# A change to a kernel

A Trainium2 kernel in raw Bass. Each change is traced through the code before it is run; then its result is given, and at the end why.

## The inputs

From the reference program:

~~~python
D_MODEL = 1024
BATCH = 1
SEQ = 512
DEPTH = 1
MIX_WIDTH = D_MODEL
CONV_WIDTH = MIX_WIDTH // 2
CONV_GROUPS = 8
CONV_K = 3
HGRN_WIDTH = MIX_WIDTH - CONV_WIDTH
HGRN_HEAD_DIM = 128
HGRN_HEADS = HGRN_WIDTH // HGRN_HEAD_DIM
CHUNK = 64
IN_COLS = 3 * CONV_WIDTH + 4 * HGRN_WIDTH
N_MEM = 256
MEM_HEADS = 4
MEM_HEAD_DIM = D_MODEL // MEM_HEADS
PEER_HEADS = 8
PEER_N_KEYS = 128
PEER_N_EXPERTS = PEER_N_KEYS * PEER_N_KEYS
PEER_DK = 128
PEER_TOPK = 16
PEER_BLOCK = 128
EPS = 1e-6
kernel_name = "hymba_conv_hgrn2_memxattn_peer"
_drawn_inputs = setup_inputs
def setup_inputs(seed: int = 0) -> dict:
    key = jax.random.key(seed)
    ks = jax.random.split(key, 24)
    f32 = jnp.float32
    L, D = DEPTH, D_MODEL
    def nrm(k, shape, scale):
        return jax.random.normal(k, shape, f32) * scale
    def gain(k, shape):
        return 1.0 + 0.02 * jax.random.normal(k, shape, f32)
    return {
        "x": jax.random.normal(ks[0], (BATCH, SEQ, D), f32),
        "mem": jax.random.normal(ks[1], (BATCH, N_MEM, D), f32),
        "mix_norm_w": gain(ks[2], (L, D)),
        "w_in": nrm(ks[3], (L, D, IN_COLS), D ** -0.5),
        "conv_w": nrm(ks[4], (L, CONV_K, CONV_WIDTH), CONV_K ** -0.5),
        "conv_norm_w": gain(ks[5], (L, CONV_WIDTH)),
        "hgrn_lb_logits": 0.1 * jax.random.normal(ks[6], (L + 1, HGRN_WIDTH), f32),
        "hgrn_norm_w": gain(ks[7], (L, HGRN_WIDTH)),
        "w_out": nrm(ks[8], (L, MIX_WIDTH, D), MIX_WIDTH ** -0.5),
        "xattn_norm_w": gain(ks[9], (L, D)),
        "mem_norm_w": gain(ks[10], (L, D)),
        "wq_mem": nrm(ks[11], (L, D, D), D ** -0.5),
        "wkv_mem": nrm(ks[12], (L, D, 2 * D), D ** -0.5),
        "wo_mem": nrm(ks[13], (L, D, D), D ** -0.5),
        "ffn_norm_w": gain(ks[14], (L, D)),
        "peer_w_query": nrm(ks[15], (L, D, PEER_HEADS * 2 * PEER_DK), D ** -0.5),
        "peer_sub_keys": nrm(ks[16], (L, PEER_HEADS, 2, PEER_N_KEYS, PEER_DK), PEER_DK ** -0.5),
        "peer_down": nrm(ks[17], (L, PEER_N_EXPERTS, D), D ** -0.5),
        "peer_up": nrm(ks[18], (L, PEER_N_EXPERTS, D), 0.5),
        "final_norm_w": gain(ks[19], (D,)),
    }
def setup_inputs(seed=0):
    import zlib
    import numpy as np
    out = dict(_drawn_inputs(seed))
    spreads = {}
    factors = {'hgrn_lb_logits': 4.178,
     'hgrn_norm_w': 3.102,
     'xattn_norm_w': 6.272,
     'mem_norm_w': 5.1,
     'final_norm_w': 8.062,
     'ffn_norm_w': 7.712}
    for name, (base, spread) in spreads.items():
        noise = np.random.default_rng([zlib.crc32(name.encode()), seed]).standard_normal(out[name].shape)
        drawn = base * np.exp(spread * noise) if base else spread * noise
        out[name] = __import__('jax').numpy.asarray(drawn.astype(out[name].dtype))
    for name, factor in factors.items():
        out[name] = (out[name] * factor).astype(out[name].dtype)
    return out
~~~

## The kernel

This version passes the check below. Parts that the changes do not touch are left out, as marked.

~~~python
from contextlib import ExitStack
import concourse.bass as bass
from concourse import mybir
F32 = mybir.dt.float32
F32R = mybir.dt.float32r
U32 = mybir.dt.uint32
ALU = mybir.AluOpType
ACT = mybir.ActivationFunctionType
AX_X = mybir.AxisListType.X
P = 128
D = 1024
KC = D // P
SEQ = 512
NT = SEQ // P
# ... lines 15 to 19 left out
CH = 64
NCH = SEQ // CH
MH = 4
DH = D // MH
PH = 8
NK = 128
TK = 16
NEG = -3.0e38
EPS = 1e-6
RING = 4
FRONT = 84
RAW0, RAW = 68, 16
USED = FRONT + RAW
ST = NT - 1
# ... lines 34 to 41 stand in the diff
HOTS = 3
PER_GROUP = 6
GROUPS = STEPS // PER_GROUP
DURING = AHEAD + PER_GROUP * GROUPS
DCH = DN // CH
# ... lines 47 to 61 stand in the diff
    ctx = ExitStack()
    with ctx:
        def sem(name):
            return ctx.enter_context(nc.semaphore(name))
        KB = 256
        with ExitStack() as over:
            def aliased(name, kb, shape, now):
                if kb > now:
                    over.enter_context(nc.sbuf_tensor(f"pad{kb}", [P, (kb - now) * KB], F32))
                return over.enter_context(nc.sbuf_tensor(name, [P] + shape, F32R))
            w_low = aliased("w_low", 28, [RING, D], 0)
            w_hi = aliased("w_high", 44, [RING, D], 44)
            hT_half = [aliased("hT_high", 60, [KC, SEQ], 60), aliased("hT_low", 76, [KC, SEQ], 76)]
            up_lo = aliased("up_low", 92, [4, D], 92)
            up_hi = aliased("up_high", 140, [4, D], 108)
            wgt_half = [aliased("wgt_high", 172, [4, DN], 156), aliased("wgt_low", 180, [4, DN], 178)]
            memT_half = [aliased("memT_high", 188, [KC, NM], 186), aliased("memT_low", 196, [KC, NM], 196)]
# ... lines 79 to 85 stand in the diff
            a = where[:, int(kb * KB):int(kb * KB) + n]
            if len(dims) == 2:
                return a.rearrange("p (a b) -> p a b", a=dims[0])
            if len(dims) == 3:
                return a.rearrange("p (a b c) -> p a b c", a=dims[0], b=dims[1])
            return a
        x = at(0, NT * D, NT, D)
        vec = at(16, NV)
        ident = at(16.5, P)
        ones = at(17, P)
        iota = at(17.5, P)
# ... lines 97 to 107 left out
        ring = at(28, RING * D, RING, D)
        hn = at(92, NT * D, NT, D)
# ... lines 110 to 120 left out
        S = at(92, HH * NCH * P, HH, NCH, P)
# ... lines 122 to 129 left out
        score = at(140, NT * 16 * NK, NT, 16 * NK)
        keysT = at(172, 16 * NK, 16, NK)
        class TopK:
            def __init__(self, lists, small):
# ... lines 134 to 140 left out
                self.posf = at(small + 4.5, 2 * PH * TK, 2, PH, TK)
                self.ebest = at(small + 5.5, PH * TK, PH, TK)
                self.hk = at(small + 6, 3 * P, 3, P)
        dense_k, sparse_k = TopK(108, 124), TopK(184, 92)
# ... lines 145 to 151 stand in the diff
        rows_b = [at(116 + 4 * j, D) for j in range(RING_B)]
        rows_c = [at(28 + 4 * j, D) if j < 4 else at(60 + 4 * j, D) for j in range(RING_C)]
        h_row = psum[:, 6:8, :].rearrange("p a b -> p (a b)")
        fin_out = at(60, NT * D, NT, D)
        iota_ps = psum[:, 3, 0:P]
# ... lines 157 to 162 stand in the diff
        gates = [at(116 + 6 * q, DCH * GT * CH, DCH, GT * CH) for q in range(4)]
        hidr = at(196, 4 * DN, 4, DN)
        ld_mem, ld_vec, ld_fin, ld_keys = (sem(n) for n in ("ld_mem", "ld_vec", "ld_fin", "ld_keys"))
        ld_x = [sem(f"ld_x{t}") for t in range(NT)]
        wt = [sem(f"weight_slot{s}") for s in range(RING)]
        block_used = sem("block_used")
        high_ready = sem("high_ready")
        low_ready = sem("low_ready")
        ld_ffn, h_row_ready, idx_ready = sem("ld_ffn"), sem("h_row_ready"), sem("idx_ready")
        ld_a = [sem(f"ld_down_rows_a{j}") for j in range(RING_A)]
        ld_b = [sem(f"ld_down_rows_b{j}") for j in range(RING_B)]
        ld_c = [sem(f"ld_up_rows{j}") for j in range(RING_C)]
        dot_done, gel3_ready, sparse_added = sem("dot_done"), sem("gel3_ready"), sem("sparse_added")
        up_high, up_low = sem("up_high"), sem("up_low")
        consts = sem("consts")
        class Norm:
            def __init__(self, name, src, dst, hT, tiles, gain, col, banks):
                self.src, self.dst, self.hT, self.tiles, self.gain, self.col, self.banks = src, dst, hT, tiles, gain, col, banks
                self.root, self.h, self.tr, self.high, self.ready = (
                    sem(f"{name}_{s}") for s in ("root", "h", "transposed", "high", "ready"))
# ... lines 183 to 185 left out
        ffnn = Norm("ffn", x, hn, hT_half, DT, V_FFN, 12, (4, 5, 6, 7))
# ... lines 187 to 189 left out
        bank_free = sem("bank_free")
        i_out, k_out, v_out = sem("i_out"), sem("k_out"), sem("v_out")
        i_done, v_done = sem("i_done"), sem("v_done")
        lb_diff, lb_exp = sem("lb_diff"), sem("lb_exp")
        fg_ready, logf_ready, G_ready, expG_ready, qk_ready = (
            sem(n) for n in ("fg_ready", "logf_ready", "G_ready", "expG_ready", "qk_ready"))
        conv_y, conv_sq, conv_sum, conv_root = (sem(n) for n in ("conv_y", "conv_sq", "conv_sum", "conv_root"))
        a_zero = sem("a_zero")
        ke_tr, ke_out, a_done, a_ready = (sem(n) for n in ("ke_tr", "ke_out", "a_done", "a_ready"))
        u_done, s_ready, o_done, o_sq, o_sum, o_root = (
            sem(n) for n in ("u_done", "s_ready", "o_done", "o_sq", "o_sum", "o_root"))
        mix_done, x_mixed = sem("mix_done"), sem("x_mixed")
        q_out, sc_done, sc_max, sc_exp, p_ready, p_tr, pT_out, ao_done, ao_out = (
            sem(n) for n in ("q_out", "sc_done", "sc_max", "sc_exp", "p_ready", "p_tr", "pT_out", "ao_done", "ao_out"))
        att_done, x_att = sem("att_done"), sem("x_att")
        qp_out, pk_done, pk_out = sem("qp_out"), sem("pk_done"), sem("pk_out")
        qs_out, ks_done, ks_out = sem("qs_out"), sem("ks_done"), sem("ks_out")
# ... lines 207 to 212 stand in the diff
        ld_hid = [sem(f"ld_hid{s}") for s in range(4)]
        hid_stored = [sem(f"hid_stored{s}") for s in range(2)]
        gelu_out, w_raw, w_high, w_ready, up_done, out_done, x_added = (
            sem(n) for n in ("gelu_out", "w_raw", "w_high", "w_ready", "up_done", "out_done", "x_added"))
        ao_high, y_ready = sem("ao_high"), sem("y_ready")
        fin_root, fin_y, out_stored = (sem(n) for n in ("fin_root", "fin_y", "out_stored"))
        dve_step, act_step, pool_step = sem("dve_step"), sem("act_step"), sem("pool_step")
        class Steps:
            def __init__(self, eng, own):
                self.eng, self.own, self.n = eng, own, 0
            def put(self, ins):
                ins.then_inc(self.own, 1)
                self.n += 1
            def end(self):
                self.eng.wait_ge(self.own, self.n)
# ... lines 228 to 232 left out
        def _(sp):
            def load_block(b, s):
                sp.dma_start(ring[:, s, :], front_w[bass.ds(b, 1)].rearrange("b p n -> (b p) n")).then_inc(wt[s], 16)
            def load_down(i, s):
                sp.dma_start(ring[:, s, :], down_in[bass.ds(i, 1)].rearrange("b p n -> (b p) n")).then_inc(wt[s], 16)
            for s in range(RING):
                sp.wait_ge(ld_x[1 + 2 * (s // 2)], 16)
                load_block(s, s)
            sp.dma_start(mem, mem_in.rearrange("(t p) d -> p t d", p=P)).then_inc(ld_mem, 16)
            sp.dma_start(fin_w, final_in.to_broadcast([P, D])).then_inc(ld_fin, 16)
            with sp.Fori(1, FRONT // RING) as r:
                for s in range(RING):
                    sp.wait_ge(block_used, r * RING + (s + 1 - RING))
                    load_block(r * RING + s, s)
            with sp.Fori(FRONT // RING, USED // RING) as r:
                for s in range(RING):
                    sp.wait_ge(block_used, r * RING + (s + 1 - RING))
                    load_block(r * RING + (s - RAW), s)
            with sp.Fori(0, NK // RING) as r:
                for s in range(RING):
                    sp.wait_ge(block_used, r * RING + (USED + s + 1 - RING))
                    load_down(r * RING + s, s)
            def load_up(i, s):
                sp.dma_start(uraw[:, s, :], up_in[bass.ds(i, 1)].rearrange("b p n -> (b p) n")).then_inc(ld_up[s], 16)
# ... lines 257 to 263 stand in the diff
            for u in range(4):
# ... lines 265 to 271 stand in the diff
                sp.wait_ge(hid_stored[s], 16 * (SPILL // 2))
            for u in range(4, KEEP):
                if u % 4 == 0:
                    if u > 4:
                        sp.wait_ge(w_raw, u - 4)
                    load_gates(block_of(u + 2 * GT), (u // 4 + 2) % 4)
                sp.wait_ge(up_done, u - 3)
                load_up(block_of(u), u % 4)
            def next_block(u, i, s, quad=True):
                if s % 4 == 0 and quad:
                    sp.wait_ge(w_raw, u - 4)
                    load_gates(i + 2 * GT, (s // 4 + 2) % 4)
                sp.wait_ge(w_raw, u - 3)
                load_hid(i, s % 4)
                sp.wait_ge(up_done, u - 3)
# ... lines 287 to 292 left out
            for n, t in enumerate(TILES_LAST):
                sp.wait_ge(fin_y, n + 1)
                sp.dma_start(out[t * P:(t + 1) * P, :], fin_out[:, t, :]).then_inc(out_stored, 16)
            sp.wait_ge(out_stored, 16 * NT)
        @block.gpsimd
        def _(pool):
# ... lines 299 to 321 left out
            def down_row(k):
                if k < DOTS_A:
                    slot, landed, ring, ahead = k % RING_A, ld_a, rows_a, RING_A
                else:
# ... lines 326 to 333 stand in the diff
                low(FRONT + i, i % 4)
                if i == FIRST_GATHER:
                    pool.wait_ge(idx_ready, 1)
                    while k < RING_A:
                        down_row(k)
                        k += 1
# ... lines 340 to 357 stand in the diff
                if k >= RING_C:
                    pool.wait_ge(sparse_added, k - RING_C + 1)
                nc.gpsimd.indirect_dma_start(rows_c[k % RING_C], None, up_rows,
                                             bass.IndirectOffsetOnAxis(idx3[:, k:k + 1].bitcast(U32), 0))\
                    .then_inc(ld_c[k % RING_C], 16)
        @block.scalar
        def _(act):
# ... lines 365 to 367 left out
            act.sem_inc(bank_free, 4)
            act.sem_inc(gelu_out, 2)
            act.sem_inc(gate_out, 3)
# ... lines 371 to 374 left out
            def root(u, t, n):
# ... lines 376 to 378 left out
                nc.scalar.activation(rs[:, cols], ms[:, cols], ACT.Exp, scale=-0.5).then_inc(u.root, 1)
# ... lines 380 to 385 left out
            def norm_high(u, chunks=range(KC)):
                for k in chunks:
                    act.wait_ge(u.tr, k + 1)
                    nc.scalar.activation(u.hT[0][:, k, 0:u.tiles * P], psum[:, u.banks[k % 4], 0:u.tiles * P], ACT.Copy,
                                         scale=vec[:, u.gain + k:u.gain + k + 1]).then_inc(u.high, 1)
            def high(b, s, landed):
                act.wait_ge(wt[s], landed)
                nc.scalar.activation(w_hi[:, s, :], ring[:, s, :], ACT.Copy).then_inc(high_ready, 1)
# ... lines 394 to 505 left out
            def attention_exp(h):
                act.wait_ge(sc_max, h + 1)
                for t in range(NT):
                    bank = 2 * ((h + 1) % 2) + t // 2
                    nc.scalar.activation(prob[:, h % 2, t, :], psum[:, bank, (t % 2) * NM:(t % 2 + 1) * NM], ACT.Exp,
                                         scale=DH ** -0.5, bias=nmx[:, 4 * (h % 2) + t:4 * (h % 2) + t + 1],
                                         accum_out=den[:, 4 * (h % 2) + t:4 * (h % 2) + t + 1]).then_inc(sc_exp, 1)
            attention_exp(0)
            for h in range(MH):
# ... lines 515 to 519 left out
                for c in range(2):
                    act.wait_ge(ao_done, 2 * h + c + 1)
                    nc.scalar.activation(hT_half[0][:, 2 * h + c, :], psum[:, 6 + c, :], ACT.Copy).then_inc(ao_high, 1)
            act.dma_start(keysT, keys_in).then_inc(ld_keys, 16)
            act.dma_start(ffn_row, ffn_in.to_broadcast([P, D])).then_inc(ld_ffn, 16)
# ... lines 525 to 531 left out
            for k in range(KC):
                act.wait_ge(ffns.tr, k // 4 + 1)
                nc.scalar.activation(hT_s[:, k, :], psum[:, k // 4, k % 4 * P:(k % 4 + 1) * P], ACT.Copy,
                                     scale=vec[:, V_FFN + k:V_FFN + k + 1]).then_inc(ffns.ready, 1)
# ... lines 536 to 539 left out
            def sparse_query_out(g):
                act.wait_ge(block_used, RAW0 + 4 * g + 4)
                nc.scalar.activation(qpT_s[:, 4 * g:4 * g + 4, :], psum[:, 2 + g % 2, :].rearrange("p (a b) -> p a b", a=4),
                                     ACT.Copy).then_inc(qs_out, 1)
            sparse_query_out(0)
            sparse_query_out(1)
            norm_high(ffnn, range(0, 4))
            sparse_query_out(2)
            norm_high(ffnn, range(4, KC))
# ... lines 549 to 554 stand in the diff
                act.wait_ge(block_used, used)
                nc.scalar.activation(qpT[:, bass.ds(j, 1), :], psum[:, 4 + s:5 + s, 0:DN], ACT.Copy).then_inc(qp_out, 1)
            query_out(0, 0, 16 * (FRONT // 4 + 1), FRONT + 1)
            for g in range(4):
                act.wait_ge(ks_done, g + 1)
                nc.scalar.activation(score[:, ST, g * 512:(g + 1) * 512], psum[:, g % 3, :], ACT.Copy).then_inc(ks_out, 1)
# ... lines 561 to 565 left out
            for j in range(12, 16):
                query_out(j, j % 4, 16 * ((FRONT + j + 2) // 4 + 1), FRONT + j + 1)
                if j == 13:
                    act.wait_ge(best_ready, 1)
                    nc.scalar.activation(sparse_k.ebest, sparse_k.ebest, ACT.Exp).then_inc(e_ready, 1)
# ... lines 571 to 573 left out
                    .then_inc(pk_out, 1)
            def early(i, s, landed, used, slot_free, done):
                act.wait_ge(block_used, used - 2)
                high(None, (s + 2) % 4, landed)
# ... lines 578 to 584 stand in the diff
            def early_at(i):
                early(i, i % 4, 16 * ((USED + i + 2) // 4 + 1), USED + i + 1, 16 * (i // 2) if i > 1 else None, i + 3)
            def early_tiles(i0, i1):
                with act.Fori(i0 // 4, i1 // 4) as r:
# ... lines 589 to 594 stand in the diff
                early_tiles(TURN_AT[n - 1] if n else 4, EXP_AT[n])
# ... lines 596 to 607 stand in the diff
                    act.wait_ge(gate_done, m + 1)
                    nc.scalar.activation(
                        stage[:, c % 2, :, m % 16 * 4:(m % 16 + 1) * 4],
                        psum[:, m % 3, :].rearrange("p (n i) -> p i n", n=4), ACT.Copy).then_inc(gate_out, 1)
                if k == CH // TB - 1:
# ... lines 613 to 633 stand in the diff
                weight_high(s, s)
            with act.Fori(1, NK // 4) as r:
                for s in range(4):
                    act.wait_ge(up_done, r * 4 + (s - 3))
# ... lines 638 to 640 left out
            for n, t in enumerate(TILES_LAST):
                if t == ST:
                    act.wait_ge(sparse_added, SLOTS)
# ... lines 644 to 647 left out
                nc.scalar.activation(rs[:, t:t + 1], ms[:, t:t + 1], ACT.Exp, scale=-0.5).then_inc(fin_root, 1)
        @block.vector
        def _(dve):
# ... lines 651 to 714 left out
            def states(h):
                dve.wait_ge(u_done, h + 1)
                for n in range(NCH - 1):
# ... lines 718 to 720 left out
                    else:
                        ins = nc.vector.scalar_tensor_tensor(S[:, h, n + 1, :], S[:, h, n, :], decay[:, h, n:n + 1], u,
# ... lines 723 to 779 left out
            def attended(h):
                for c in range(2):
                    dve.wait_ge(ao_high, 2 * h + c + 1)
                    nc.vector.tensor_tensor(hT_half[1][:, 2 * h + c, :], psum[:, 6 + c, :],
                                            hT_half[0][:, 2 * h + c, :].bitcast(F32), ALU.subtract).then_inc(ao_out, 1)
# ... lines 785 to 802 left out
            def dots(first, count):
                for k in range(first, first + count):
                    if k < DOTS_A:
                        slot, landed, ring, n = k % RING_A, ld_a, rows_a, k // RING_A
# ... lines 807 to 814 stand in the diff
                    step.put(nc.vector.max(vals[:, 0:8], values))
                k = dots(k, between[0])
                step.end()
# ... lines 818 to 824 left out
                k = dots(k, between[2])
                step.end()
                for values, vals, index in lists:
                    step.put(nc.vector.max_index(index[:, 8:16], vals[:, 8:16], values))
# ... lines 829 to 835 stand in the diff
                half = u.top.rearrange("p (h q) k -> p h q k", q=2)
                step(nc.vector.tensor_tensor(
                    u.cand.rearrange("p h (a b) -> p h a b", a=TK),
                    half[:, :, 0, :].rearrange("p h (a b) -> p h a b", b=1).to_broadcast([P, PH, TK, TK]),
                    half[:, :, 1, :].rearrange("p h (a b) -> p h a b", a=1).to_broadcast([P, PH, TK, TK]), ALU.add))
                k = top16([(u.cand[:, h, :], u.best[:, h, :], u.pos[:, h, :].bitcast(U32)) for h in range(PH)], k, between_cand)
                nc.vector.tensor_tensor(u.ebest, u.best, u.best[:, :, 0:1].to_broadcast([P, PH, TK]), ALU.subtract)\
                    .then_inc(best_ready, 1)
                step(nc.vector.tensor_scalar(u.posd.bitcast(U32), u.pos.bitcast(U32), 4, None, ALU.logical_shift_right))
                step(nc.vector.tensor_copy(u.posf[:, 0], u.posd.bitcast(U32)))
                step(nc.vector.tensor_scalar(u.posd.bitcast(U32), u.pos.bitcast(U32), TK - 1, None, ALU.bitwise_and))
                step(nc.vector.tensor_copy(u.posf[:, 1], u.posd.bitcast(U32)))
                halff = topf.rearrange("p (h q) k -> p h q k", q=2)
                if hk_free:
                    dve.wait_ge(hk_tr, hk_free)
                for q in range(2):
                    step.put(nc.vector.tensor_tensor(
                        u.onehot.rearrange("p h (k a) -> p (h k) a", a=TK),
                        u.posf[:, q].rearrange("p h (k b) -> p (h k) b", b=1).to_broadcast([P, PH * TK, TK]),
                        iota_ps[:, 0:TK].rearrange("p (b a) -> p b a", b=1).to_broadcast([P, PH * TK, TK]), ALU.is_equal))
                    k = dots(k, 1 if between_hot > 3 * q else 0)
                    step.end()
                    step.put(nc.vector.tensor_tensor(
                        u.onehot.rearrange("p h (k a) -> p h k a", a=TK),
                        u.onehot.rearrange("p h (k a) -> p h k a", a=TK),
# ... lines 861 to 867 stand in the diff
                return k
            def gates_of(u, dst, exps):
                dve.wait_ge(e_ready, exps)
                step(nc.vector.tensor_reduce(esum[:, 0:PH], u.ebest, AX_X, ALU.add))
                step(nc.vector.reciprocal(esum[:, 8:16], esum[:, 0:8]))
                return nc.vector.tensor_tensor(dst.rearrange("p (h k) -> p h k", k=TK), u.ebest,
                                               esum[:, 8:16].rearrange("p (h k) -> p h k", k=1).to_broadcast([P, PH, TK]),
                                               ALU.mult)
# ... lines 876 to 912 stand in the diff
                                        ALU.subtract).then_inc(up_low, 1)
            def sparse_up(k, s, landed, added):
                dve.wait_ge(ld_c[s], landed)
                if added is not None:
                    dve.wait_ge(sparse_added, added)
                nc.vector.scalar_tensor_tensor(x[:, ST, :], rows_c[s], w3[:, bass.ds(k, 1)], x[:, ST, :],
                                               ALU.mult, ALU.add).then_inc(sparse_added, 1)
            def weigh(i, s, quad, gate_landed, landed, kept_hid=None):
                dve.wait_ge(ld_gate[quad], gate_landed)
                if kept_hid is None:
                    dve.wait_ge(ld_hid[s % 4], landed)
                else:
                    dve.wait_ge(gelu_out, landed)
                nc.vector.tensor_tensor(
                    wraw[:, s % 4, :].rearrange("p (c n) -> p c n", n=CH),
                    (hidr[:, s % 4, :] if kept_hid is None else kept_hid).rearrange("p (c n) -> p c n", n=CH),
                    gates[quad][:, :, (s % 4) * CH:(s % 4 + 1) * CH], ALU.mult).then_inc(w_raw, 1)
# ... lines 930 to 967 left out
        def _(pe):
# ... lines 969 to 990 left out
            def columns(b, s, rhs, n, bank):
                pe.wait_ge(low_ready, b + 1)
                for k in range(KC):
                    ins = three(psum[:, bank, 0:n], [w[:, s % 4, k * P:(k + 1) * P] for w in w_half],
                                [r[:, k, 0:n] for r in rhs], k == 0, k == KC - 1)
                ins.then_inc(block_used, 1)
# ... lines 997 to 1007 left out
            def rows(b, lhs, banks, k0, tile_done=None, order=None):
# ... lines 1009 to 1142 left out
            def scores(h):
# ... lines 1144 to 1195 left out
            pe.wait_ge(ffnn.ready, KC)
# ... lines 1197 to 1213 left out
            for c in range(4 * DT):
# ... lines 1215 to 1217 left out
                    pe.wait_ge(pk_out, c - 1 if c >= 10 else c - 3)
                for hp in range(4 * g, 4 * g + 4):
                    ins = nc.tensor.matmul(psum[:, PB[c], hp % 4 * NK:(hp % 4 + 1) * NK], qpT[:, hp, t * P:(t + 1) * P],
                                           keysT[:, hp, :], start=True, stop=True)
# ... lines 1222 to 1230 stand in the diff
                        ins = nc.tensor.matmul(psum[:, (2 * h + m) % 3, j % 4 * P:(j % 4 + 1) * P],
                                               hot[:, h % HOTS, 1, j * P:(j + 1) * P], hot[:, h % HOTS, 0, j * P:(j + 1) * P],
                                               start=True, stop=True)
                    ins.then_inc(gate_done, 1)
            def second_product(i, s, first=False, last=False):
                pe.wait_ge(up_low, i + 1)
                pe.wait_ge(w_ready, i + 1)
                for o in range(2 * DT):
                    if first and o in (4, 5):
                        pe.wait_ge(gelu_out, NK - 1 + o - 4 + 1)
                    ins = three(psum[:, o, :], [w[:, s, (o // 2) * P:(o // 2 + 1) * P] for w in wgt_half],
                                [u[:, s, (o % 2) * 512:(o % 2 + 1) * 512] for u in up_half], first, last)
                    if last:
                        ins.then_inc(out_done, 1)
# ... lines 1245 to 1264 stand in the diff
            pe.wait_ge(gate_out, 2 * STEPS + 3)
            second_product(0, 0, first=True)
            for s in range(1, 4):
# ... lines 1268 to 1273 left out
def kernel(**inputs):
# ... lines 1275 to 1298 left out
    arrays = {
# ... lines 1300 to 1302 left out
        "down_in": down, "down_rows": i["peer_down"][0], "up_in": i["peer_up"][0].reshape(NK, P, D)}
    arrays = {k: np.ascontiguousarray(v) for k, v in arrays.items()}
    nc = bacc.Bacc("TRN2", target_bir_lowering=False, num_devices=1)
# ... lines 1306 to 1312 stand in the diff
~~~

## The check

Each version is built for the chip and then run in the instruction-level simulator with its race detector on. The run must end, and the outputs must be finite and agree with the reference within bounds. A version can fail by a data race, a semaphore race, a deadlock, NaN or inf, wrong values, a read of memory that it has not written, or a refusal by the build. The simulator fills memory that was never written with NaN and refuses most reads of bytes that still belong to an earlier tile.

## Change 1, to the kernel above

~~~diff
--- before.py
+++ after.py
@@ -34,8 +34,9 @@
 DT = NT - 1
 DN = DT * P
 TILES_LAST = (ST, 0, 1, 2)
-EXP_AT = (16, 36, 56)
-TURN_AT = (20, 40, 60)
+CHOSEN = (DT - 1, 0, 1)
+EXP_AT = (16, 40, 64)
+TURN_AT = (24, 48, 68)
 AHEAD = TURN_AT[-1]
 TB = 8
 STEPS = DN // TB
@@ -47,15 +48,37 @@
 GT = 4
 SLOTS = PH * TK
 RING_A, RING_B, RING_C = 5, 4, 8
-DOTS_SCORES = ((2, 2, 2, 2),) * 3
-DOTS_CAND = (1, 1, 1, 1)
-DOTS_HOT = (6, 6, 6)
-DOTS_A = 54
-DOTS_STEP = (2, 1, 2, 1, 2, 1)
-DOTS_B = GROUPS * sum(DOTS_STEP)
+EDGE = 32
+PARTS = P // EDGE
+EDGE_SLOTS = SLOTS // PARTS
+DE = DN - EDGE
+E0 = P - EDGE
+ROWS = SLOTS + EDGE_SLOTS
+DOTS_SCORES = (3, 2, 2, 2)
+DOTS_CAND = (1, 1, 1, 2)
+DOTS_HOT = 6
+DOTS_CHOICES = 60
+DOTS_A = 65
+DOTS_STEP = (2, 1, 2, 1, 2, 2)
+FIRST_EDGE = 32
+TAIL = 3
+TAIL_STEPS = DE // TB
+EDGE_GELU, EDGE_GATE, EDGE_TURN = 16, 19, 24
 FIRST_GATHER = 0
 KEEP = 16
 SPILL = NK - KEEP
+def row_stream():
+    stream, own, edge = [], 0, 0
+    for k in range(ROWS):
+        if edge < EDGE_SLOTS and k >= FIRST_EDGE and (k % 2 == 0 or k >= DOTS_A):
+            stream.append((True, edge))
+            edge += 1
+        else:
+            stream.append((False, own))
+            own += 1
+    return stream
+STREAM = row_stream()
+EDGE_DONE = max(k for k in range(ROWS) if STREAM[k][0]) + 1
 V_MIX, V_CONV, V_HGRN, V_LB0, V_LB1, V_ATT, V_MEM, V_FFN, V_CW = 0, 8, 12, 16, 20, 24, 32, 40, 48
 NV = V_CW + 3 * CC
 def build(nc, x_in, mem_in, vecs_in, final_in, ffn_in, front_w, keys_in, down_in, down_rows, up_in, out, gate_dram, hid_dram):
@@ -79,7 +102,7 @@
             w_half, up_half = (w_hi, w_low), (up_hi, up_lo)
         kept = ctx.enter_context(nc.sbuf_tensor("kept", [P, 44 * KB], F32))
         ctx.enter_context(nc.sbuf_tensor("under_w", [P, 16 * KB], F32))
-        arena = ctx.enter_context(nc.sbuf_tensor("arena", [P, 146 * KB], F32))
+        arena = ctx.enter_context(nc.sbuf_tensor("arena", [P, 37776], F32))
         psum = ctx.enter_context(nc.psum_tensor("psum", [P, 8, 512], F32))
         def at(kb, n, *dims):
             where, kb = (kept, kb) if kb < 44 else (arena, kb - 60)
@@ -145,7 +168,14 @@
         hk = dense_k.hk
         esum = at(27.75, 16)
         hkT = at(132, 3 * DN, 3, DN)
-        hid = [at(138, DN), at(204, DN)]
+        hk_last = at(136.5, 3 * P, 3, P)
+        hid = [at(138, DE), at(204, DE)]
+        idx_last = at(139.5, SLOTS)
+        edge_idx, edge_dot, edge_gel = (at(206 + 0.125 * j, EDGE_SLOTS) for j in range(3))
+        edge_back = at(206.5, SLOTS)
+        edge_h = at(60, KC * SEQ, KC, SEQ)[:, :, DN:SEQ]
+        tail_neg = at(207, DN // TB * TAIL, DN // TB, TAIL)
+        tail_off = at(26, TAIL * P, TAIL, P)
         idx3, gate3, dot3, gel3, w3 = (at(23.5 + 0.5 * j, SLOTS) for j in range(5))
         ffn_row = at(180, D)
         rows_a = [at(184 + 4 * j, D) for j in range(RING_A)]
@@ -157,6 +187,7 @@
         topf = psum[:, 1, 0:16 * TK].rearrange("p (a b) -> p a b", a=16)
         hot = at(92, HOTS * 2 * TB * P, HOTS, 2, TB * P)
         stage = at(140, 2 * P * CH, 2, P, CH)
+        hid_ones = [at(156, 10 * DN, 10, DN), at(186, 6 * DN, 6, DN), at(196, 4 * DN, 4, DN)]
         hid_kept = [at(156 + 1.5 * j if j < 10 else 186 + 1.5 * (j - 10), DN) for j in range(KEEP)]
         uraw = at(92, 4 * D, 4, D)
         wraw = at(108, 4 * DN, 4, DN)
@@ -207,6 +238,7 @@
         best_ready, e_ready, hk_ready, hk_tr, hkT_out = (
             sem(n) for n in ("best_ready", "e_ready", "hk_ready", "hk_tr", "hkT_out"))
         hot_ready, gate_done, gate_out = (sem(n) for n in ("hot_ready", "gate_done", "gate_out"))
+        hot_tail, edge_moved = sem("hot_tail"), sem("edge_moved")
         stored = [sem(f"gates_stored{s}") for s in range(2)]
         ld_up = [sem(f"ld_up{s}") for s in range(4)]
         ld_gate = [sem(f"ld_gate{s}") for s in range(4)]
@@ -257,7 +289,7 @@
             def load_gates(i, s):
                 sp.dma_start(gates[s], gate_dram[:, :, bass.ds(i * CH, GT * CH)]).then_inc(ld_gate[s], 16)
             def load_hid(i, s):
-                sp.dma_start(hidr[:, s, :], hid_dram[bass.ds(i, 1)].rearrange("b p n -> (b p) n")).then_inc(ld_hid[s], 16)
+                sp.dma_start(hidr[:, s, 0:DE], hid_dram[bass.ds(i, 1)].rearrange("b p n -> (b p) n")).then_inc(ld_hid[s], 16)
             def block_of(u):
                 return u + SPILL if u < KEEP else u - KEEP
             sp.wait_ge(gate_done, 2 * STEPS)
@@ -265,7 +297,7 @@
                 load_up(block_of(u), u)
             for s in range(2):
                 sp.wait_ge(stored[s], 16 * (DCH // 2))
-            sp.wait_ge(dot_done, SLOTS)
+            sp.wait_ge(dot_done, ROWS)
             for q in range(3):
                 load_gates(block_of(q * GT), q)
             for s in range(2):
@@ -326,8 +358,11 @@
                     slot, landed, ring, ahead = (k - DOTS_A) % RING_B, ld_b, rows_b, RING_B
                 if k - ahead >= (0 if k < DOTS_A else DOTS_A):
                     pool.wait_ge(dot_done, k - ahead + 1)
-                nc.gpsimd.indirect_dma_start(ring[slot], None, down_rows,
-                                             bass.IndirectOffsetOnAxis(idx3[:, k:k + 1].bitcast(U32), 0))\
+                edge, j = STREAM[k]
+                if edge and j == 0:
+                    pool.wait_ge(edge_moved, 2 * 16 * PARTS)
+                nc.gpsimd.indirect_dma_start(ring[slot], None, down_rows, bass.IndirectOffsetOnAxis(
+                    (edge_idx if edge else idx3)[:, j:j + 1].bitcast(U32), 0))\
                     .then_inc(landed[slot], 16)
             k = 0
             for i in range(AHEAD + 2):
@@ -340,18 +375,18 @@
                 while k < DOTS_A and i > FIRST_GATHER and (k - RING_A) * (AHEAD - 4 - FIRST_GATHER) < (i - FIRST_GATHER - 1) * (DOTS_A - RING_A):
                     down_row(k)
                     k += 1
-            pool.wait_ge(hk_ready, DT)
-            pool.wait_ge(hk_tr, DT)
+            pool.wait_ge(hk_ready, DT - 1)
+            pool.wait_ge(hk_tr, DT - 1)
             while k < DOTS_A + RING_B:
                 down_row(k)
                 k += 1
             for i in range(AHEAD + 2, NK):
                 low(FRONT + i, i % 4)
                 for _ in range(DOTS_STEP[i % PER_GROUP] if i < DURING else 2):
-                    if k < SLOTS:
+                    if k < ROWS:
                         down_row(k)
                         k += 1
-            assert k == SLOTS
+            assert k == ROWS
             up_rows = up_in.rearrange("b p n -> (b p) n")
             pool.wait_ge(block_used, USED + NK)
             for k in range(SLOTS):
@@ -549,6 +584,10 @@
             for s in range(2):
                 high(None, s, 16 * (FRONT // 4 + 1))
             sparse_query_out(3)
+            act.wait_ge(ffnn.h, DT)
+            for q in range(PARTS):
+                act.dma_start(edge_h[q * EDGE:(q + 1) * EDGE], hn[E0:P, DT - 1, :].rearrange("p (k n) -> p k n", k=KC))\
+                    .then_inc(edge_moved, 16)
             def query_out(j, s, landed, used):
                 act.wait_ge(block_used, used - 2)
                 high(None, (s + 2) % 4, landed)
@@ -578,7 +617,7 @@
                 act.wait_ge(block_used, used)
                 if slot_free is not None:
                     act.wait_ge(hid_stored[s % 2], slot_free)
-                nc.scalar.activation(hid[s % 2], psum[:, 4 + s % 2, 0:DN], ACT.Gelu).then_inc(gelu_out, 1)
+                nc.scalar.activation(hid[s % 2], psum[:, 4 + s % 2, 0:DE], ACT.Gelu).then_inc(gelu_out, 1)
                 act.wait_ge(gelu_out, done)
                 act.dma_start(hid_dram[bass.ds(i, 1)].rearrange("b p n -> (b p) n"), hid[s % 2])\
                     .then_inc(hid_stored[s % 2], 16)
@@ -589,6 +628,13 @@
                     for s in range(4):
                         early(r * 4 + s, s, r * 16 + 16 * ((USED + s + 2) // 4 + 1), r * 4 + (USED + s + 1),
                               r * 32 + 16 * (s // 2), r * 4 + (s + 3))
+            def turned_out(t, turned):
+                rows = turned.rearrange("p (a b) -> p a b", a=3)
+                step.put(nc.scalar.activation(tail_neg[:, t * P // TB:(t + 1) * P // TB, :],
+                                              rows[:, 2, :].rearrange("p (g e) -> p g e", e=TB)[:, :, TB - TAIL:TB],
+                                              ACT.Copy, scale=-1.0))
+                step.end()
+                nc.scalar.activation(hkT[:, :, t * P:(t + 1) * P], rows, ACT.Copy).then_inc(hkT_out, 1)
             for i in range(4):
                 early_at(i)
             for n in range(DT):
@@ -596,12 +642,60 @@
                 act.wait_ge(best_ready, n + 2)
                 nc.scalar.activation(dense_k.ebest, dense_k.ebest, ACT.Exp).then_inc(e_ready, 1)
                 early_tiles(EXP_AT[n], TURN_AT[n])
-                act.wait_ge(hk_tr, n + 1)
-                nc.scalar.activation(hkT[:, :, n * P:(n + 1) * P], psum[:, 0, 0:3 * P].rearrange("p (a b) -> p a b", a=3), ACT.Copy)\
-                    .then_inc(hkT_out, 1)
+                if n == 0:
+                    act.wait_ge(idx_ready, 2)
+                    for q in range(PARTS):
+                        act.dma_start(edge_idx[q * EDGE:(q + 1) * EDGE, :],
+                                      idx_last[E0:P, q * EDGE_SLOTS:(q + 1) * EDGE_SLOTS]).then_inc(edge_moved, 16)
+                else:
+                    act.wait_ge(hk_tr, n)
+                    turned_out(CHOSEN[n], psum[:, 0, 0:3 * P])
+            def hot_tails(n, s):
+                if n:
+                    act.wait_ge(hot_tail, n)
+                step.end()
+                for e in range(TAIL):
+                    t = n * TB + TB - TAIL + e
+                    step.put(nc.scalar.activation(tail_off[:, e, :], iota, ACT.Abs, scale=-1.0, bias=hkT[:, 1, t:t + 1]))
+                step.end()
+                for e in range(TAIL):
+                    j = TB - TAIL + e
+                    t = n * TB + j
+                    ins = nc.scalar.activation(hot[:, s, 1, j * P:(j + 1) * P], tail_off[:, e, :], ACT.Relu,
+                                               scale=tail_neg[:, n, e:e + 1], bias=hkT[:, 2, t:t + 1])
+                    if e < TAIL - 1:
+                        step.put(ins)
+                ins.then_inc(hot_tail, 1)
+            def keep(i):
+                j = i - SPILL
+                if j == 0:
+                    act.wait_ge(stored[0], 16 * (DCH // 2))
+                if j == 10:
+                    act.wait_ge(stored[1], 16 * (DCH // 2))
+                if i + 2 < NK:
+                    act.wait_ge(block_used, USED + i - 1)
+                    high(None, (i + 2) % 4, 16 * ((USED + i + 2) // 4 + 1))
+                act.wait_ge(block_used, USED + i + 1)
+                nc.scalar.activation(hid_kept[j][:, 0:DE], psum[:, 4 + i % 2, 0:DE], ACT.Gelu).then_inc(gelu_out, 1)
+            act.wait_ge(hkT_out, DT - 1)
+            for n in range(HOTS):
+                hot_tails(n, n)
             for n in range(STEPS):
                 c, k = n // (CH // TB), n % (CH // TB)
-                early_at(AHEAD + n)
+                if n == EDGE_GELU:
+                    act.wait_ge(dot_done, EDGE_DONE)
+                    step(nc.scalar.activation(edge_gel, edge_dot, ACT.Gelu))
+                    for q in range(PARTS):
+                        act.dma_start(edge_back[E0:P, q * EDGE_SLOTS:(q + 1) * EDGE_SLOTS],
+                                      edge_gel[q * EDGE:(q + 1) * EDGE, :]).then_inc(edge_moved, 16)
+                if n == EDGE_TURN:
+                    act.wait_ge(hk_tr, DT)
+                    turned_out(CHOSEN[0], psum[:, 0, 0:3 * P])
+                    act.wait_ge(hkT_out, DT)
+                if AHEAD + n < SPILL:
+                    early_at(AHEAD + n)
+                else:
+                    keep(AHEAD + n)
                 if k == 0 and c >= 2:
                     act.wait_ge(stored[c % 2], 16 * (c // 2))
                 for m in (2 * n, 2 * n + 1):
@@ -613,21 +707,15 @@
                     act.wait_ge(gate_out, 2 * (n + 1) + 3)
                     act.dma_start(gate_dram[:, c, :], stage[:, c % 2].rearrange("p i n -> p (i n)"))\
                         .then_inc(stored[c % 2], 16)
-            early_tiles(DURING, SPILL)
-            for j in range(KEEP):
-                i = SPILL + j
-                if j == 0:
-                    act.wait_ge(stored[0], 16 * (DCH // 2))
-                if j == 10:
-                    act.wait_ge(stored[1], 16 * (DCH // 2))
-                if i + 2 < NK:
-                    act.wait_ge(block_used, USED + i - 1)
-                    high(None, (i + 2) % 4, 16 * ((USED + i + 2) // 4 + 1))
-                act.wait_ge(block_used, USED + i + 1)
-                nc.scalar.activation(hid_kept[j], psum[:, 4 + i % 2, 0:DN], ACT.Gelu).then_inc(gelu_out, 1)
+                if n + HOTS < TAIL_STEPS:
+                    hot_tails(n + HOTS, n % HOTS)
+                elif n + HOTS == TAIL_STEPS:
+                    act.sem_inc(hot_tail, STEPS - TAIL_STEPS)
+            for i in range(max(DURING, SPILL), NK):
+                keep(i)
                 if i >= NK - 3:
                     high_up(i - NK + 3, i - NK + 3, 16)
-            act.wait_ge(dot_done, SLOTS)
+            act.wait_ge(dot_done, ROWS)
             nc.scalar.activation(gel3, dot3, ACT.Gelu).then_inc(gel3_ready, 1)
             high_up(3, 3, 16)
             for s in range(4):
@@ -807,8 +895,15 @@
                     else:
                         slot, landed, ring, n = (k - DOTS_A) % RING_B, ld_b, rows_b, (k - DOTS_A) // RING_B
                     dve.wait_ge(landed[slot], 16 * (n + 1))
-                    nc.vector.tensor_tensor_reduce(ring[slot], ring[slot], h_row, 1.0, 0.0, ALU.mult, ALU.add,
-                                                   dot3[:, k:k + 1]).then_inc(dot_done, 1)
+                    edge, j = STREAM[k]
+                    if edge:
+                        row = ring[slot].rearrange("p (k n) -> p k n", k=KC)
+                        ins = nc.vector.tensor_tensor_reduce(row, row, edge_h, 1.0, 0.0, ALU.mult, ALU.add,
+                                                             edge_dot[:, j:j + 1])
+                    else:
+                        ins = nc.vector.tensor_tensor_reduce(ring[slot], ring[slot], h_row, 1.0, 0.0, ALU.mult, ALU.add,
+                                                             dot3[:, j:j + 1])
+                    ins.then_inc(dot_done, 1)
                 return first + count
             def top16(lists, k, between):
                 for values, vals, index in lists:
@@ -829,7 +924,7 @@
                 k = dots(k, between[3])
                 step.end()
                 return k
-            def choose(scores, u, k, between_scores, between_cand, between_hot, hk_free):
+            def choose(scores, u, k, between_scores, between_cand, between_hot, hk, hk_free):
                 k = top16([(scores[:, j * NK:(j + 1) * NK], u.top[:, j, :], u.topi[:, j, :].bitcast(U32)) for j in range(16)],
                           k, between_scores)
                 step(nc.vector.tensor_copy(topf, u.topi.bitcast(U32)))
@@ -861,7 +956,7 @@
                         halff[:, :, q, :].rearrange("p h (b a) -> p h b a", b=1).to_broadcast([P, PH, TK, TK]), ALU.mult))
                     k = dots(k, 1 if between_hot > 3 * q + 1 else 0)
                     step.end()
-                    step.put(nc.vector.tensor_reduce(u.hk[:, q, :], u.onehot.rearrange("p h (k a) -> p (h k) a", a=TK),
+                    step.put(nc.vector.tensor_reduce(hk[:, q, :], u.onehot.rearrange("p h (k a) -> p (h k) a", a=TK),
                                                      AX_X, ALU.add))
                     k = dots(k, 1 if between_hot > 3 * q + 2 else 0)
                     step.end()
@@ -876,37 +971,55 @@
             dve.wait_ge(qs_out, 4)
             step(nc.vector.tensor_copy(iota_ps, iota))
             dve.wait_ge(ks_out, 4)
-            choose(score[:, ST, :], sparse_k, 0, (0, 0, 0, 0), (0, 0, 0, 0), 0, 0)
+            choose(score[:, ST, :], sparse_k, 0, (0, 0, 0, 0), (0, 0, 0, 0), 0, sparse_k.hk, 0)
             nc.vector.scalar_tensor_tensor(idx3.bitcast(U32), sparse_k.hk[:, 0, :], float(NK), sparse_k.hk[:, 1, :],
                                            ALU.mult, ALU.add).then_inc(idx_ready, 1)
             step(gates_of(sparse_k, gate3, 1))
             dve.wait_ge(ld_ffn, 16)
             dve.wait_ge(qp_out, 16)
             step(nc.vector.tensor_tensor(h_row, hn[:, ST, :], ffn_row, ALU.mult))
+            dve.wait_ge(edge_moved, 16 * PARTS)
+            step(nc.vector.tensor_tensor(edge_h, edge_h, ffn_row.rearrange("p (k n) -> p k n", k=KC), ALU.mult))
             dve.wait_ge(pk_out, 4 * DT)
             kd = 0
-            for n in range(DT):
-                kd = choose(score[:, n, :], dense_k, kd, DOTS_SCORES[n], DOTS_CAND, DOTS_HOT[n], n)
-                gates_of(dense_k, hk[:, 2, :], n + 2).then_inc(hk_ready, 1)
-            assert kd == DOTS_A
+            for n, t in enumerate(CHOSEN):
+                kd = choose(score[:, t, :], dense_k, kd, DOTS_SCORES, DOTS_CAND, DOTS_HOT, hk if n else hk_last, max(n - 1, 0))
+                if n:
+                    gates_of(dense_k, hk[:, 2, :], n + 2).then_inc(hk_ready, 1)
+                else:
+                    nc.vector.scalar_tensor_tensor(idx_last.bitcast(U32), hk_last[:, 0, :], float(NK), hk_last[:, 1, :],
+                                                   ALU.mult, ALU.add).then_inc(idx_ready, 1)
+                    step(gates_of(dense_k, hk_last[:, 2, :], n + 2))
+            assert kd == DOTS_CHOICES
+            kd = dots(kd, DOTS_A - DOTS_CHOICES)
             def hots(n, s):
                 nc.vector.tensor_tensor(
                     hot[:, s, 0, :].rearrange("p (n j) -> p n j", n=TB),
                     hkT[:, 0, n * TB:(n + 1) * TB].rearrange("p (n j) -> p n j", j=1).to_broadcast([P, TB, P]),
                     iota_ps.rearrange("p (n j) -> p n j", n=1).to_broadcast([P, TB, P]),
                     ALU.is_equal)
-                for j in range(n * TB, (n + 1) * TB):
+                for j in range(n * TB, (n + 1) * TB - (TAIL if n < TAIL_STEPS else 0)):
                     ins = nc.vector.tensor_scalar(hot[:, s, 1, j % TB * P:(j % TB + 1) * P], iota_ps, hkT[:, 1, j:j + 1],
                                                   hkT[:, 2, j:j + 1], ALU.is_equal, ALU.mult)
                 ins.then_inc(hot_ready, 1)
             for n in range(STEPS):
                 if n == 0:
+                    dve.wait_ge(hkT_out, DT - 1)
+                if n == EDGE_GATE:
+                    dve.wait_ge(edge_moved, 3 * 16 * PARTS)
+                    nc.vector.tensor_tensor(hk_last[E0:P, 2, :], hk_last[E0:P, 2, :], edge_back[E0:P, :], ALU.mult)\
+                        .then_inc(hk_ready, 1)
+                if n == CHOSEN[0] * P // TB:
                     dve.wait_ge(hkT_out, DT)
                 if n >= HOTS:
                     dve.wait_ge(gate_done, 2 * (n + 1 - HOTS))
                 hots(n, n % HOTS)
                 kd = dots(kd, DOTS_STEP[n % PER_GROUP])
-            kd = dots(kd, SLOTS - kd)
+            kd = dots(kd, ROWS - kd)
+            for s in range(2):
+                dve.wait_ge(stored[s], 16 * (DCH // 2))
+            for ones_of in hid_ones:
+                step(nc.vector.memset(ones_of[:, :, DE:DN], 1.0))
             def low_up(i, s):
                 dve.wait_ge(up_high, i + 1)
                 nc.vector.tensor_tensor(up_lo[:, s, :], uraw[:, s, :], up_hi[:, s, :].bitcast(F32),
@@ -1222,9 +1335,10 @@
                 ins.then_inc(pk_done, 1)
             def first_product(i, s):
                 pe.wait_ge(gelu_out, i + 1)
-                columns(i + FRONT, s, hT_half, DN, 4 + s % 2)
+                columns(i + FRONT, s, hT_half, DE, 4 + s % 2)
             def gate_step(n, h):
                 pe.wait_ge(hot_ready, n + 1)
+                pe.wait_ge(hot_tail, n + 1)
                 for m in range(2):
                     pe.wait_ge(gate_out, n * 2 + (m + 1))
                     for j in range(4 * m, 4 * m + 4):
@@ -1245,20 +1359,30 @@
                 if not last:
                     ins.then_inc(up_done, 1)
             pe.wait_ge(pk_out, 8)
-            for n in range(DT):
-                with pe.Fori(TURN_AT[n - 1] // 4 if n else 0, TURN_AT[n] // 4) as r:
-                    for s in range(4):
-                        first_product(r * 4 + s, s)
-                pe.wait_ge(hk_ready, n + 1)
-                if n:
-                    pe.wait_ge(hkT_out, n)
+            def turn_chosen(n, where):
+                pe.wait_ge(hk_ready, n)
                 for j in range(3):
-                    ins = nc.tensor.transpose(psum[:, 0, j * P:(j + 1) * P], hk[:, j, :], ident)
+                    ins = nc.tensor.transpose(psum[:, 0, j * P:(j + 1) * P], where[:, j, :], ident)
                 ins.then_inc(hk_tr, 1)
-            with pe.Fori(0, STEPS // 12) as r:
-                for h in range(12):
-                    first_product(r * 12 + (AHEAD + h), h % 4)
-                    gate_step(r * 12 + h, h)
+            with pe.Fori(0, TURN_AT[1] // 4) as r:
+                for s in range(4):
+                    first_product(r * 4 + s, s)
+            turn_chosen(1, hk)
+            with pe.Fori(TURN_AT[1] // 4, TURN_AT[2] // 4) as r:
+                for s in range(4):
+                    first_product(r * 4 + s, s)
+            pe.wait_ge(hkT_out, 1)
+            turn_chosen(2, hk)
+            for half in range(2):
+                if half:
+                    pe.wait_ge(gate_out, 2 * EDGE_TURN + 1)
+                    turn_chosen(3, hk_last)
+                with pe.Fori(half * EDGE_TURN // 12, (half + 1) * EDGE_TURN // 12) as r:
+                    for h in range(12):
+                        first_product(r * 12 + (AHEAD + h), h % 4)
+                        if half and h == 0:
+                            pe.wait_ge(hkT_out, DT)
+                        gate_step(r * 12 + h, h)
             with pe.Fori(DURING // 4, NK // 4) as r:
                 for s in range(4):
                     first_product(r * 4 + s, s)
@@ -1306,7 +1430,7 @@
     args = [nc.dram_tensor(k, v.shape, mybir.dt.from_np(v.dtype), kind="ExternalInput").ap() for k, v in arrays.items()]
     args.append(nc.dram_tensor("out", (SEQ, D), F32, kind="ExternalOutput").ap())
     args.append(nc.dram_tensor("gate_dram", (P, DCH, NK * CH), F32, kind="Internal").ap())
-    args.append(nc.dram_tensor("hid_dram", (NK, P, DN), F32, kind="Internal").ap())
+    args.append(nc.dram_tensor("hid_dram", (NK, P, DE), F32, kind="Internal").ap())
     build(nc, *args)
     r = run_bass_kernel_spmd(nc, [arrays], core_ids=[0])
     return r.results[0]["out"].reshape(1, SEQ, D)
~~~

### Trace

1. Hunks in order.
 - Constants: CHOSEN=(2,0,1), EXP_AT/TURN_AT, EDGE=32, DE=352, ROWS=160, STREAM, dot counts.
 - Arena becomes 37776 floats.
 - New buffers: `hk_last`, `idx_last`, `edge_*`, `tail_neg`, `tail_off`, `hid_ones`. New semaphores: `hot_tail`, `edge_moved`.
 - SP: `load_hid` moves DE columns and waits for `dot_done` ROWS.
 - Pool: gathers follow STREAM.
 - ACT: edge DMAs, `turned_out`, `hot_tails`, and `keep` inside the step loop.
 - DVE: edge dots, reordered choices, shortened `hots`, memsets of ones.
 - PE: products over DE columns, `turn_chosen`, split gate loop. `hid_dram` shrinks to DE.

2. Space. `tail_neg` starts at (207-60)*256=37632 and holds 48*3=144 floats, ending at 37776, exactly the arena. The total is 44+16 KiB plus 151104 bytes, which is 212544 bytes. The Trainium skill gives about 208 KiB usable per partition, 212992 bytes. It fits by a few hundred bytes, and the aliased tensors printed end at 204 KiB.

3. Overlaps, in KiB.
 - `hkT` 132–136.5, `hk_last` 136.5–138, `hid[0]` 138–139.375, `idx_last` 139.5–140, score and stage from 140.
 - `hid[1]` 204–205.375, edge_idx/dot/gel 206–206.375, `edge_back` 206.5–207.
 - `tail_off` 26–27.5 lies between `w3` (ends 26) and `esum` (27.75). Some neighbours are left out.
 - `gates[3]` 134–140 reuses `hk_last` and `idx_last`. Their last readers precede `gate_done` and `dot_done`, on which SP waits.

4. `edge_h` is columns 384:512 of the high hT. Could a reader still want the old bytes? ACT issues the DMA after `act.wait_ge(ffnn.h, DT)` and after `sparse_query_out(3)`, which waits for the last sparse query block. The dense products read only `0:n` with n at most 384. The source `hn[96:128, 2]` lies in 100–104, while the printed part of sparse_k's small area ends at 99.5. `hot` overwrites the source only after DVE's wait on `edge_moved` 64. Every partition of `edge_h` is filled before the multiply.

5. Could different increments meet one `edge_moved` wait? Batch one ends at 64. Batch two is issued after `idx_ready` 2, which DVE raises after its wait for 64. Batch three follows `dot_done` 80, which needs gathers behind Pool's wait for 128. So 64, 128 and 192 each name one batch, and all four DMAs must be complete.

6. STREAM: edges at k=32,34,…,64 make 17, then k=65..79 make 15, total 32, so EDGE_DONE=80. The remaining 128 fill `dot3`. Each choice takes 9+5+6=20 dots, so 60, then 5 more reach DOTS_A=65.

7. Deadlock at the first edge gather? k=32 needs 27*64 < (i-1)*60, so i=30. `low(30)` precedes it; block 30's high part comes from ACT's `early(28)`, after the index DMAs issued at tile 24. ACT's wait for `idx_ready` 2 there needs dots 0..19; gather 19 is issued at i=16. Second choice: `best_ready` 3 needs dot 33, gathered at i=31, while ACT stands at tile 40. Third: dot 53 is gathered at i=53, with ACT at 64. Pool's k=45 needs dot 40, which needs `e_ready` 3, raised at tile 40, and it is issued at i=44, when block 41 has long been lowered. No cycle.

8. Ring B. Pool waits for `hk_ready` and `hk_tr` 2; `hk_tr` 2 comes after PE's 68 products, 0 to 67. `rows_b` covers `hk` at 130, already transposed. Pool reaches k=69, adds 77 over i=70..115 to reach 146, then twos up to 160: the assertion holds. Finishing i=70+m needs at most DVE step m+1, which needs gate steps to m-2, hence products to 66+m. Their low parts exist.

9. Edge gate chain. kd=80 follows DVE step 8. ACT at n=16 waits for it and sends `edge_back`; DVE at n=19 waits for 192 and multiplies `hk_last[96:128]`. Both SBUF inputs start in one quadrant, as the Trainium skill asks of VectorE. Hots 15 precede step 19, so ACT can reach n=16.

10. `turn_chosen(3)` writes bank 0. Its last gate user before step 24 is index 45, whose evacuation brings `gate_out` to 3+46=49, the value waited for. PE then waits for `hkT_out` 3 before gate index 48, again bank 0. ACT at n=24 waits for `hk_tr` 3. DVE needs tile 2 only at n=32, `hot_tails` only after n=29. Product 92 can run first because block 92's high part came at `early(90)`.

11. Tail columns. `hot_tails` writes the last 3 of 8 blocks, DVE the first 5. The reuse of slot n%3 follows ACT's `gate_done` waits for step n. `tail_off` is reused after the own wait on `hot_tail`. The value is relu(gate - gate*|i-key|): gate at zero distance, else at most 0. It needs gate ≥ 0, true for softmax gates; the signed edge tokens are steps 44..47, left whole to DVE.

12. `act.sem_inc(hot_tail, 4)` runs at n=41 on the sequencer. Could it pass the Relu of `hot_tails(43)`? Between them `early_at(109)` issues a Gelu and waits with `act.wait_ge(gelu_out, done)`. The ScalarE queue is strict FIFO, so the earlier Relu is finished. The total becomes 48, matching the last PE wait.

13. `keep` in the loop: i=112 at n=44. `stored[0]` 48 counts c=0,2,4, and c=4 is sent at n=39. `hid_kept[0..3]` 156–162 lies in stage half 0 (140–172), while c=5 writes half 1 (172–204). No cycle, no overwrite. The removed `early_tiles(116,112)` would have no tiles to cover; the final loop resumes at 116.

14. Columns 352:384 of `hidr` and `hid_kept` were never loaded now: are they read unwritten? `hid_ones` covers 156, 186 and 196 with exact strides, and memsets them to 1.0 on DVE after both `stored` waits, before any weighing. ACT Gelu and SP loads write only `0:DE`. The edge weight is gate*gelu times 1, as intended.

15. Index mapping: partition q*32+e, column j is token 96+e, slot q*32+j; `edge_back` inverts it. CHOSEN order and `hkT` columns agree: turn 1 is tile 0, turn 2 tile 1, turn 3 tile 2. `hk` is rewritten at n=2 only after `hk_tr` 1.

16. The riskiest new access is the bank 0 transpose among gate steps, closed by `pe.wait_ge(gate_out, 2 * EDGE_TURN + 1)` and the `hkT_out` wait after it. The tight SBUF sum and the unseen neighbours of `tail_off` remain the residual risk. No fault follows from the printed lines; a pass is forecast.

Verdict before the run: it passes the check (chance of passing: 82 in 100).

### Result

The version passed the check. It also gave the right result on a Trainium2 chip.

## Why change 1 passed

A near version failed with a data race:

~~~text
PsumBankConflict: PSUM bank conflict (core 0): PE WRITE(psum) and the earlier DVE READ(psum) both use PSUM bank 3, partitions 0-31, and nothing orders them: the earlier instruction is DVE instruction #1117 and engine PE is only synchronized with DVE instructions through #1107.
[cut]
~~~

From that version to this one (the hunks that bear on the fault; 3 others are left out):

~~~diff
--- before.py
+++ after.py
@@ -690,5 +691,5 @@
                 if n == EDGE_TURN:
                     act.wait_ge(hk_tr, DT)
-                    turned_out(CHOSEN[0], psum[:, 3, P:4 * P])
+                    turned_out(CHOSEN[0], psum[:, 0, 0:3 * P])
                     act.wait_ge(hkT_out, DT)
                 if AHEAD + n < SPILL:
@@ -1357,24 +1360,27 @@
                     ins.then_inc(up_done, 1)
             pe.wait_ge(pk_out, 8)
-            def turn_chosen(n, where, bank, col):
+            def turn_chosen(n, where):
                 pe.wait_ge(hk_ready, n)
                 for j in range(3):
-                    ins = nc.tensor.transpose(psum[:, bank, col + j * P:col + (j + 1) * P], where[:, j, :], ident)
+                    ins = nc.tensor.transpose(psum[:, 0, j * P:(j + 1) * P], where[:, j, :], ident)
                 ins.then_inc(hk_tr, 1)
             with pe.Fori(0, TURN_AT[1] // 4) as r:
                 for s in range(4):
                     first_product(r * 4 + s, s)
-            turn_chosen(1, hk, 0, 0)
+            turn_chosen(1, hk)
             with pe.Fori(TURN_AT[1] // 4, TURN_AT[2] // 4) as r:
                 for s in range(4):
                     first_product(r * 4 + s, s)
             pe.wait_ge(hkT_out, 1)
-            turn_chosen(2, hk, 0, 0)
+            turn_chosen(2, hk)
             for half in range(2):
                 if half:
-                    turn_chosen(3, hk_last, 3, P)
+                    pe.wait_ge(gate_out, 2 * EDGE_TURN + 1)
+                    turn_chosen(3, hk_last)
                 with pe.Fori(half * EDGE_TURN // 12, (half + 1) * EDGE_TURN // 12) as r:
                     for h in range(12):
                         first_product(r * 12 + (AHEAD + h), h % 4)
+                        if half and h == 0:
+                            pe.wait_ge(hkT_out, DT)
                         gate_step(r * 12 + h, h)
             with pe.Fori(DURING // 4, NK // 4) as r:
~~~

The easiest place to break is the third transpose, which now runs between two halves of the gate loop while DVE builds later hots. Its PSUM bank must be one that no other engine can be using.

The near version called `turn_chosen(3, hk_last, 3, P)`, so PE wrote bank 3 columns 128 to 511. `iota_ps = psum[:, 3, 0:P]` is in the same bank, and `hots` reads it on DVE. PE had waited only for the hots it consumed, while DVE may run up to HOTS=3 steps ahead. The message names PE WRITE against DVE READ in bank 3. The reader is likely one of those hots, as instruction #1117 is not shown in the code. Disjoint columns do not help: the Trainium skill's PSUM page makes the collision one of bank and quadrant, and the message agrees.

The passing version transposes into bank 0, which DVE does not read in this phase. Its remaining users are PE gates and ACT copies. `pe.wait_ge(gate_out, 2 * EDGE_TURN + 1)` is 49 = 3 + 46, so index 45, the last bank-0 gate, has been copied out. `pe.wait_ge(hkT_out, DT)` then holds index 48 until ACT has read the transpose.

The trace in hindsight. The forecast was right. Step 10 decided it: index 45, the value 49 and the `hkT_out` wait before index 48 all recount correctly. Step 10 did not mention that bank 3 holds `iota_ps`, the reason bank 0 was needed; the near run supplies that. Step 11 rightly noted that steps 44 to 47 go whole to DVE. In the Relu form a negative gelu-scaled gate there would come out wrong. The pass settles step 16's doubts about the tight SBUF sum and, in the simulator, about the neighbours of `tail_off`, and the chip run gave the right result. Steps 3 and 4 leaned partly on left-out lines.

To carry over. When a transpose is moved in among pipelined steps, list every engine that reads or writes any column of its PSUM bank, constants included, and check that PE waits for the last such access before the write and for the copy-out before the bank's next use.
